# A change to a kernel

A Trainium2 kernel in Tile. Each change is traced through the code before it is run; then its result is given, and at the end why.

## The inputs

From the reference program:

~~~python
D_MODEL = 1024
BATCH = 1
SEQ = 512
DEPTH = 2
HEAD_DIM = 64
BLOCK = 128
A_Q_HEADS = 8
A_KV_HEADS = 2
A_WINDOW = 128
B_Q_HEADS = 8
B_KV_HEADS = 2
CMP_LEN = 32
CMP_STRIDE = 16
CMP_HIDDEN = 128
SLC_LEN = 64
N_SLC = 16
N_LOCAL_SLC = 2
B_WINDOW = 512
D_FF = 2816
CONV_WIDTH = 3
ROPE_THETA = 10000.0
EPS = 1e-6
TINY = 1e-30
A_WIDTH = A_Q_HEADS * HEAD_DIM
A_KV_WIDTH = A_KV_HEADS * HEAD_DIM
B_WIDTH = B_Q_HEADS * HEAD_DIM
B_KV_WIDTH = B_KV_HEADS * HEAD_DIM
N_NSA_GATES = 3 * B_Q_HEADS
IN_SIZES = (A_WIDTH, A_KV_WIDTH, A_KV_WIDTH,
            B_WIDTH, B_KV_WIDTH, B_KV_WIDTH, B_KV_WIDTH, B_KV_WIDTH, B_KV_WIDTH, B_KV_WIDTH,
            N_NSA_GATES, D_MODEL, D_MODEL)
IN_COLS = sum(IN_SIZES)
SSM_HEAD_DIM = 64
SSM_HEADS = D_MODEL // SSM_HEAD_DIM
SSM_WIDTH = SSM_HEADS * SSM_HEAD_DIM
SSM_GROUPS = 2
SSM_STATE = 128
SSM_CONV = 7
SSM_CHUNK = 128
ATTN_HEAD_DIM = 64
ATTN_HEADS = D_MODEL // ATTN_HEAD_DIM
ATTN_KV_HEADS = ATTN_HEADS // 4
WINDOW = 128
def setup_inputs(seed=0):
    out = dict(first_inputs(seed))
    for name, value in second_inputs(seed + 1).items():
        if name != "x":
            out[name + "_2"] = value
    return out
def setup_inputs(seed=0):
    import zlib
    import numpy as np
    out = dict(_drawn_inputs(seed))
    spreads = {}
    factors = {'cmp_b1': 3.645,
     'ffn_conv_b': 4.15,
     'conv_b_2': 8.0,
     'd_skip_2': 2.67,
     'attn_sink_2': 8.0,
     'ffn_conv_b_2': 8.0,
     'rel_bias_2': 2.743}
    for name, (base, spread) in spreads.items():
        noise = np.random.default_rng([zlib.crc32(name.encode()), seed]).standard_normal(out[name].shape)
        drawn = base * np.exp(spread * noise) if base else spread * noise
        out[name] = __import__('jax').numpy.asarray(drawn.astype(out[name].dtype))
    for name, factor in factors.items():
        out[name] = (out[name] * factor).astype(out[name].dtype)
    return out
~~~

## The kernel

This version passes the check below. Parts that the changes do not touch are left out, as marked.

~~~python
import math
from contextlib import ExitStack
import numpy as np
import concourse.bass as bass
import concourse.tile as tile
from concourse import mybir
from concourse._compat import with_exitstack
F32 = mybir.dt.float32
F32R = mybir.dt.float32r
I32 = mybir.dt.int32
AF = mybir.ActivationFunctionType
OP = mybir.AluOpType
AX = mybir.AxisListType
T = 512
D = 1024
KT = 8
# ... lines 17 to 19 left out
NSLOT = 66
# ... lines 21 to 198 left out
def trunk_kernel(ctx: ExitStack, tc: tile.TileContext, xT, positions, wts, cst_d, oh_d, rb_d, cw1_d,
# ... lines 200 to 203 left out
    V, A, G, PE = nc.vector, nc.scalar, nc.gpsimd, nc.tensor
    cpool = ctx.enter_context(tc.tile_pool(name="cpool", bufs=1))
    ppool = ctx.enter_context(tc.tile_pool(name="ppool", bufs=2))
    wpool = ctx.enter_context(tc.tile_pool(name="wpool", bufs=4))
    dpool = ctx.enter_context(tc.tile_pool(name="dpool", bufs=1, space=bass.MemoryType.DRAM))
    psum = ctx.enter_context(tc.tile_pool(name="psum", bufs=1, space=bass.MemoryType.PSUM))
    pools = {}
    def big(name, dt=F32):
        return pools["t"].tile([128, T], dt, tag="t", name=name)
    def small(n, name, bufs=2):
        return pools["s"].tile([128, n], F32, tag=name, name=name, bufs=bufs)
    banks, held = list(range(8)), {}
    def bank(name, hold=False):
        b = banks.pop(0)
        t = psum.tile([128, T], F32, tag=f"b{b}", name=name)
        if hold:
            held[id(t)] = (b, t)
        else:
            banks.append(b)
        return t
    def free(t):
        banks.append(held.pop(id(t))[0])
    busy = {"act": False}
    class Stream:
# ... lines 228 to 237 left out
        def load(self, upto):
            while self.loaded < min(upto, NCHUNK):
                c = self.loaded
                r = wpool.tile([128, CH * 128], F32, tag="raw", name="wraw", bufs=4)
# ... lines 242 to 244 left out
        def conv(self, upto, later=False):
            while self.conved < min(upto, NCHUNK):
                c = self.conved
                r = self.raw.pop(c)
                h = wpool.tile([128, CH * 128], F32R, tag="wh", name="wh", bufs=4)
                lo = wpool.tile([128, CH * 128], F32R, tag="wl", name="wl", bufs=4)
                if BYV[c]:
                    self.subs.append((lo, r, h))
                else:
                    A.activation(lo, r, AF.Copy, scale=-1.0)
                    G.dma_start(out=lo, in_=wts[c], accum_op=OP.add)
                if busy["act"] and not BYV[c]:
                    G.tensor_copy(h, r)
                else:
                    A.activation(h, r, AF.Copy)
# ... lines 260 to 264 left out
        def defer(self, n, fn):
            self.later.append((self.t + n, fn))
# ... lines 267 to 275 left out
        def next(self, key):
# ... lines 277 to 284 left out
            s = slice(128 * i, 128 * i + 128)
# ... lines 286 to 299 left out
    def load_x(x=None, m=None):
        x = [] if x is None else x
        for i in range(KT) if m is None else (m,):
            t = big("x")
            nc.sync.dma_start(t, resid["d"][:, i, :])
            x.append(t)
        return x
    def store_x(x, name):
        d = dpool.tile([128, KT, T], F32, name=name)
# ... lines 309 to 312 left out
    def load_params(kind, l):
        n, src = (NP1, prm1_d) if kind == 1 else (NP2, prm2_d)
        t = ppool.tile([128, max(NP1, NP2)], F32, tag="prm", name="prm")
        nc.sync.dma_start(t[:, :n], src[l])
        prm[kind, l] = t
    load_params(1, 0)
    cst = cpool.tile([128, NCST], F32, name="cst")
    def C(name):
        o, n = _CS[name]
        return cst[:, o:o + n]
    ident = C("ident")
    ones = cpool.tile([128, 128], F32, name="ones")
    V.memset(ones, 1.0)
    epst = cpool.tile([128, 1], F32, name="epst")
    V.memset(epst, EPS)
    def split(h, lo, src, eng_l=None, scale=None):
        if scale is None:
            A.activation(h, src, AF.Copy)
            (eng_l or V).tensor_sub(lo, src, h.bitcast(F32))
        else:
            A.activation(h, src, AF.Identity, bias=0.0, scale=scale)
            V.scalar_tensor_tensor(lo, src, scale, h.bitcast(F32), op0=OP.mult, op1=OP.subtract)
    class Squares:
# ... lines 336 to 340 left out
        def square(self, src, scale=1.0):
            q = big("sq")
            A.activation(q, src, AF.Square, scale=scale)
            return q
        def add(self, src, scale=1.0):
            self.take(self.square(src, scale))
        def take(self, q):
            if self.i < 2 or (self.late and self.i == self.n - 1):
                self.p.append(q)
# ... lines 350 to 355 left out
        def sums(self, upto):
            if self.stat is None:
                self.stat = bank("stat", True)
                self.done = 0
            for a in range(self.done, upto):
                for j in range(4):
                    PE.matmul(self.stat[:, 128 * a + j:128 * a + j + 1], self.p[a][:, 128 * j:128 * j + 128],
                              ones[:, 0:1], start=True, stop=True)
            self.done = upto
    def rstd_a(sq, n, act=False):
        sq.sums(len(sq.p))
        ps = sq.stat
        v = small(4, "var")
        V.tensor_reduce(v, ps[:, 0:128 * len(sq.p)].rearrange("p (a j) -> p j a", j=128)[:, 0:4, :], AX.X, OP.add)
        free(ps)
        r4 = small(4, "rs")
        if act:
            A.activation(v, v, AF.Sqrt, bias=epst, scale=1.0 / n)
            V.reciprocal(r4, v)
            return r4
        t4 = small(4, "rt")
        V.tensor_scalar(v, v, 1.0 / n, EPS, op0=OP.mult, op1=OP.add)
        V.tensor_scalar(r4.bitcast(I32), v.bitcast(I32), -0.5, float(0x5F3759DF), op0=OP.mult, op1=OP.add)
        for _ in range(3):
            V.tensor_mul(t4, r4, r4)
            V.scalar_tensor_tensor(t4, t4, -0.5, v, op0=OP.mult, op1=OP.mult)
            V.scalar_tensor_tensor(r4, t4, 1.5, r4, op0=OP.add, op1=OP.mult)
        return r4
    def warm_sqrt():
        A.activation(small(1, "warm"), epst, AF.Sqrt)
    def keep_warm(n):
        t = bank("warm")
        for _ in range(n):
            PE.matmul(t[:, 0:128], ones, ones, start=True, stop=True)
    def spread(r4):
        pb = bank("statb", True)
        for j in range(4):
            PE.transpose(pb[:, 128 * j:128 * j + 128], r4[:, j:j + 1].to_broadcast([128, 128]), ident)
        return pb
    def rstd_b(r4, name="R"):
        R = big(name)
        pb = spread(r4)
# ... lines 398 to 402 left out
    class Tiles(list):
        rest = None
        def __init__(self):
            self.due = []
        def then(self, f):
            if self.rest is None:
                f()
            else:
                self.due.append(f)
    HA, HB = slice(0, T // 2), slice(T // 2, T)
    def mm3(acc, w, x, first, last, cs=None):
# ... lines 414 to 417 left out
        PE.matmul(acc, wh, xh, start=first, stop=False)
        PE.matmul(acc, wl, xh, start=False, stop=False)
        PE.matmul(acc, wh, xl, start=False, stop=last)
    def dense(keys, hs, evac):
        acc = bank("acc", True)
# ... lines 423 to 432 left out
    def dense_parts(keys, hs, cut, evacs):
        accs = [bank("acc", True) for _ in evacs]
        n = len(hs)
        for a, b in ((0, cut), (cut, n)):
            for acc, evac in zip(accs, evacs):
# ... lines 438 to 443 left out
    def dense_group(keys, hs, evacs, sq, store, x=None, after=None):
        accs = [bank("acc", True) for _ in range(4)]
        n = KT
        r4 = []
        if hs.rest is None:
# ... lines 449 to 454 left out
            r4.append(rstd_a(sq, D))
        else:
            c0 = W.t // CH
            ws = {}
            for k in range(n):
                for a, acc in enumerate(accs):
# ... lines 461 to 463 left out
                next(hs.rest, None)
            for k in range(n):
                for a, acc in enumerate(accs):
                    mm3(acc, ws.pop((k, a)), hs[k], k == 0, k == n - 1, HB)
                next(hs.rest, None)
                if k % 2 and k < n - 1:
                    W.release(c0 + k // 2)
            run(hs.rest)
            hs.rest = None
# ... lines 473 to 475 left out
            W.defer(3, lambda: r4.append(rstd_a(sq, D)))
        def finish():
            store["R"] = rstd_b(r4[0])
            late = [ev(acc) for acc, ev in zip(accs, evacs)]
# ... lines 480 to 486 left out
        W.defer(5 if r4 else 7, finish)
# ... lines 488 to 493 left out
    def prep(x, gcol, late=False):
        hs, sq = Tiles(), Squares(late=late)
        def f(m):
            h, lo = big("h", F32R), big("hl", F32R)
            split(h, lo, x[m], scale=gcol[:, m:m + 1])
            hs.append((h, lo))
# ... lines 500 to 519 left out
    def run_units(units, lags, fill, per, tail=0, prep=()):
# ... lines 521 to 525 left out
        while step < n + lags[-1] or pend:
# ... lines 527 to 529 left out
            for k in reversed(range(len(lags))):
                u = step - lags[k]
                if 0 <= u < n:
                    for d, f in units[u][k]() or []:
                        pend.setdefault(step + d, []).append(f)
# ... lines 535 to 542 left out
    LO, HI = slice(0, 64), slice(64, 128)
    def pieces_of(gen, n):
        return [lambda: next(gen, None)] * n
    def stack_q(X, h, get):
        r = get()
        rows, other = ((LO, HI), (HI, LO))[h % 2]
        X[h] = t = big("X", F32R)
        A.activation(t[rows], r[rows], AF.Copy)
        yield
        V.tensor_sub(t[other], r[rows], t[rows].bitcast(F32))
    def stack_k(K, g, get, move=V.tensor_copy):
        r = get()
        rows, other = ((LO, HI), (HI, LO))[g % 2]
        K[g] = h, lo = big("KH", F32R), big("KL", F32R)
        A.activation(h[rows], r[rows], AF.Copy)
        yield
        move(h[other], h[rows])
        yield
        V.tensor_sub(lo[rows], r[rows], h[rows].bitcast(F32))
        yield
        move(lo[other], lo[rows])
    def at(step, every, fns):
        return [(step + every * i, fn) for i, fn in enumerate(fns)]
    def scores(sp, w, X, K, i, k0):
        x = X[:, 128 * i:128 * i + 128]
        PE.matmul(sp[:, 0:w], x, K[0][:, k0:k0 + w], start=True, stop=False)
        PE.matmul(sp[:, 0:w], x, K[1][:, k0:k0 + w], start=False, stop=True)
    def head_units(h, score, ranges, order, vt, o, final):
        p, hd = {}, {}
        rows, other = ((LO, HI), (HI, LO))[h % 2]
        left = {i: sum(a <= i <= b for a, b in ranges.values()) for i in range(4)}
        def unit(j):
# ... lines 575 to 580 left out
            def Tt():
                pt = bank("pt", True)
                for n, i in enumerate(range(i0, i1 + 1)):
                    t, b0 = p[i]
                    PE.transpose(pt[:, 128 * n:128 * n + 128], t[:, 128 * (kb - b0):128 * (kb - b0) + 128], ident)
# ... lines 586 to 590 left out
                A.activation(th[:, 0:w], pt[:, 0:w], AF.Copy)
                u["t"] = th, tl
                def lower():
                    V.tensor_sub(tl[:, 0:w], pt[:, 0:w], th[:, 0:w].bitcast(F32))
                    free(pt)
                return [(0, lower)]
            def Vv():
                if j == 0:
                    hd["ps"] = bank("ops", True)
                for n, t in enumerate(u.pop("t")):
                    PE.matmul(hd["ps"][:, 128 * i0:128 * i0 + w], vt()[:, 128 * kb:128 * kb + 128], t[:, 0:w],
# ... lines 602 to 604 left out
                ps = hd.pop("ps")
                def shift():
                    if h % 2 == 0:
                        o["t"], o["of"] = big("ot"), big("of")
                    A.activation(o["of"][rows], ps[other], AF.Copy)
                def fold():
                    V.tensor_add(o["t"][rows], ps[rows], o["of"][rows])
                    free(ps)
# ... lines 613 to 617 left out
    def widen(o, den):
        o["f"] = wide = big("dw")
        A.activation(wide.rearrange("p (c d) -> p c d", c=8), den[:, :, None].to_broadcast([128, 8, 64]), AF.Copy)
    def spread_pair(o):
        wide = o.pop("f")
        pb = bank("dsp", True)
        for i in range(4):
            PE.transpose(pb[:, 128 * i:128 * i + 128], wide[:, 128 * i:128 * i + 128], ident)
# ... lines 626 to 630 left out
    def value_parts(pt, s, name):
        v = pt.rearrange("p (b s d) -> p b s d", b=4, s=2)[:, :, s, :]
        t = big(name, F32R)
        t4 = t.rearrange("p (b a d) -> p b a d", b=4, a=2)
        A.activation(t4[:, :, 0, :], v, AF.Copy)
# ... lines 636 to 640 left out
    def rope_tables():
# ... lines 642 to 646 left out
        V.tensor_scalar(ang, ang, C("invf"), None, op0=OP.mult)
        yield
        parts2pi = []
        rest = 2 * math.pi
        for bits in (8, 8, 8):
            e = math.frexp(rest)[1]
            c = math.floor(rest * 2.0 ** (bits - e)) / 2.0 ** (bits - e)
            parts2pi.append(c)
            rest -= c
        parts2pi.append(float(np.float32(rest)))
# ... lines 657 to 672 left out
        cs, sn = cpool.tile([128, T], F32, name="cosT"), cpool.tile([128, T], F32, name="sinT")
        A.activation(cs, neg, AF.Sin)
        A.activation(sn, ang, AF.Sin, scale=C("sign"))
        rope["cos"], rope["sin"] = cs, sn
    def layer1(l, x, hs, sq, gnext, side):
# ... lines 678 to 702 left out
        def swap(src):
            sw = big("swap")
            for b in range(4):
                o = b ^ 1
                nc.sync.dma_start(sw[32 * b:32 * b + 32, :], src[32 * o:32 * o + 32, :])
            return sw
        def rotate(src, sw, name):
            r = big(name)
            V.tensor_mul(r, src, rope["cos"])
            G.tensor_mul(sw, sw, rope["sin"])
            V.tensor_add(r, r, sw)
            return r
        def tokens(src, name):
            pt = bank("tok")
            for j in range(4):
                PE.transpose(pt[:, 128 * j:128 * j + 128], src[:, 128 * j:128 * j + 128], ident)
            return [value_parts(pt, s, name) for s in range(2)]
        cmp = {}
        def windows(src):
            out = []
            for g in range(2):
                t2 = big("t2")
                nc.sync.dma_start(t2[0:64, :], src[64 * g:64 * g + 64, :])
                nc.sync.dma_start(t2[64:128, 0:T - 1], src[64 * g:64 * g + 64, 1:T])
                out.append(t2)
            return out
        def add_pos(kv, t2):
            pos = pc("pos")[:, 16 * kv:16 * kv + 16]
            out = []
            for q in range(2):
                gt = big("gt").rearrange("p (i g n) -> p i g n", i=8, g=2)
                for g in range(2):
                    base = t2[g][:, 16 * q:16 * q + 1]
                    view = bass.AP(tensor=base.tensor, offset=base.offset, ap=[base.ap[0], [2, 8], [16, 31]])
                    V.tensor_tensor(gt[:, :, g, 0:31], view,
                                    pos[:, 8 * q:8 * q + 8][:, :, None].to_broadcast([128, 8, 31]), OP.add)
                out.append(gt)
            return out
        def hidden(kv, gt):
            ps = bank("hid")
            hid = ps[:, 0:64].rearrange("p (g n) -> p g n", g=2)[:, :, 0:31]
            for i in range(16):
                PE.matmul(hid, cw1[kv, i // 4][:, 128 * (i % 4):128 * (i % 4) + 128], gt[i // 8][:, i % 8, :, 0:31],
                          start=(i == 0), stop=(i == 15))
            b = pc("b1")[:, kv:kv + 1]
            xx = small(64, "cx").rearrange("p (g n) -> p g n", g=2)
            V.memset(xx, 0.0)
            V.tensor_scalar(xx[:, :, 0:31], hid, b, None, op0=OP.add)
            q = small(64, "cq").rearrange("p (g n) -> p g n", g=2)
# ... lines 752 to 754 left out
            A.activation(q, q, AF.Tanh, scale=math.sqrt(2.0 / math.pi))
            hg = small(64, "chg").rearrange("p (g n) -> p g n", g=2)
            V.scalar_tensor_tensor(hg, q, 1.0, xx, op0=OP.add, op1=OP.mult)
            cmp["hg", kv] = hg
            if kv:
                for g in range(2):
                    cmp["hrep", g] = small(128, "hrep")
                    V.tensor_copy(cmp["hrep", g].rearrange("p (r n) -> p r n", r=4),
                                  hg[:, g:g + 1, :].to_broadcast([128, 4, 32]))
        def hidden2(kv):
            hg = cmp.pop(("hg", kv))
            w2 = pc("w2")[:, 64 * kv:64 * kv + 64]
            po = bank("cmp")
            if kv == 0:
                kbd = small(128, "kbd")
                V.memset(kbd, 0.0)
                for rows in (LO, HI):
                    PE.matmul(po[rows, 0:64], w2, hg, start=True, stop=True)
                for g in range(2):
                    for r, rows in enumerate((LO, HI)):
                        c = 64 * g + 32 * r
                        V.tensor_scalar(kbd[rows, c:c + 32], po[rows, 32 * g:32 * g + 32], 0.5, None, op0=OP.mult)
                cmp["k"] = kbd
            else:
                vbd = big("vbd")
                V.memset(vbd, 0.0)
                for g in range(2):
                    PE.matmul(po[:, 64 * g:64 * g + 64], cmp.pop(("hrep", g)), w2, start=True, stop=True)
# ... lines 783 to 787 left out
        def cmp_scores(i):
            ps = bank("sc")
            for j in range(4):
                PE.matmul(ps[:, 64 * j:64 * j + 64], st[f"qb{j}"][:, 128 * i:128 * i + 128],
                          cmp["k"][:, 64 * (j // 2):64 * (j // 2) + 64], start=True, stop=True)
            sc = small(256, "csc", bufs=3)
            s3 = sc.rearrange("p (h n) -> p h n", h=8)
            m = C("cneg")[:, 32 * i:32 * i + 32]
            V.tensor_tensor(s3, ps[:, 0:256].rearrange("p (h n) -> p h n", h=8),
                            m[:, None, :].to_broadcast([128, 8, 32]), OP.add)
            def part1():
                mx = small(8, "cmx")
                V.tensor_reduce(mx, s3, AX.X, OP.max)
                V.tensor_tensor(s3, s3, mx[:, :, None].to_broadcast([128, 8, 32]), OP.subtract)
                A.activation(sc, sc, AF.Exp, scale=0.125)
            def part2():
                V.tensor_tensor(s3, s3, C("c01")[:, None, 32 * i:32 * i + 32].to_broadcast([128, 8, 32]), OP.mult)
                den = small(8, "cden")
# ... lines 806 to 809 left out
            def part3():
                den = cmp.pop(("den", i))
                V.tensor_mul(den, den, st["gate"][:, i, :, 0])
                V.tensor_tensor(s3, s3, den[:, :, None].to_broadcast([128, 8, 32]), OP.mult)
                cmp["p", i] = sc
            return [(0, part1), (1, part2), (2, part3)]
        def cmp_trans(i):
            if i % 2 == 0:
                cmp["pt", i // 2] = big("cpt")
            sc = cmp.pop(("p", i))
            pt = bank("cptp")
            for g in range(2):
                PE.transpose(pt[:, 128 * g:128 * g + 128], sc[:, 128 * g:128 * g + 128], ident)
            A.activation(cmp["pt", i // 2][:, 256 * (i % 2):256 * (i % 2) + 256], pt[:, 0:256], AF.Copy)
        X = {}
        def head(src, h):
            def get():
                r = src[h // 2]
                if h % 2:
                    src[h // 2] = None
# ... lines 830 to 881 left out
        def gates():
            pt = bank("gnt")
            gn = st.pop("gn")
            for j in range(4):
                PE.transpose(pt[:, 32 * j:32 * j + 32], gn[0:32, 128 * j:128 * j + 128], ident[0:32, 0:32])
            gt = small(96, "gate", bufs=2)
            g3 = gt.rearrange("p (i n) -> p i n", i=4)
            A.activation(g3, pt[:, 0:128].rearrange("p (i n) -> p i n", i=4)[:, :, 0:24], AF.Tanh, scale=0.5)
            V.tensor_scalar(gt, gt, 0.5, 0.5, op0=OP.mult, op1=OP.add)
            st["gate"] = gt.rearrange("p (i h b) -> p i h b", i=4, h=8)
        ta, tb, mx = {}, {}, {}
        def gate_evac(store, m):
            def f(acc):
                t = big("gx")
                V.tensor_mul(t, acc, st["R"])
                A.activation(t, t, AF.Tanh, scale=0.5)
# ... lines 898 to 907 left out
        nsink = small(8, "nsink")
        V.tensor_scalar(nsink, pc("sink"), -1.0, None, op0=OP.mult)
        def split_pair(ot, dst):
            h, lo = big("oh", F32R), big("ol", F32R)
            split(h, lo, ot, G)
            dst.append((h, lo))
        half = []
        def halves(name):
            if half:
                return half.pop()
            t = big(name)
            half.append(t[:, 256:512])
            return t[:, 0:256]
        def score_of(h, X, K, mask, k0, init, nm, den, last):
            def f(i):
# ... lines 923 to 925 left out
                sp = bank("sp")
# ... lines 927 to 929 left out
                p = big("p") if mask.shape[1] > 256 else halves("p")
                V.tensor_tensor_reduce(p[:, 0:w], sp[:, 0:w], mask[:, mask.shape[1] - w:], -0.125, init, OP.add, OP.min,
                                       nm[:, col:col + 1])
                A.activation(p[:, 0:w], p[:, 0:w], AF.Exp, bias=nm[:, col:col + 1], scale=-1.0,
# ... lines 934 to 941 left out
        for a in range(4):
            nm, den = small(8, "nm", bufs=8), small(8, "den", bufs=8)
            o = {}
            def fin(a=a, o=o, nm=nm, den=den):
                e4 = nsink[:, None, 2 * a:2 * a + 2].to_broadcast([128, 4, 2])
                sk = small(8, "sk")
                V.tensor_tensor(sk.rearrange("p (i h) -> p i h", i=4), nm.rearrange("p (i h) -> p i h", i=4), e4,
                                OP.subtract)
                A.activation(sk, sk, AF.Exp)
                def scale():
# ... lines 952 to 954 left out
                return [(2, scale), (5, lambda: spread_pair(o)), (6, lambda: factor_pair(o)),
                        (7, lambda: split_pair(o.pop("t"), oaT))]
            for e in range(2):
                h = 2 * a + e
                units += head_units(
                    h, score_of(h, X, kA, C("maskA"), lambda i: max(0, i - 1), nsink[:, h:h + 1], nm, den, True),
# ... lines 961 to 975 left out
        for a in range(4):
            acc = {}
            for br, (kk, vv) in enumerate((("s", vs), ("w", vw))):
                nm, den = small(8, "nm", bufs=8), small(8, "den", bufs=8)
# ... lines 980 to 990 left out
                def join(a, acc):
                    g = a // 2
                    pc_ = bank("oc")
                    for i in range(4):
                        PE.matmul(pc_[:, 128 * i:128 * i + 128],
                                  cmp["v"][:, 256 * g + 128 * (a % 2):256 * g + 128 * (a % 2) + 128],
                                  cmp["pt", i // 2][:, 256 * (i % 2) + 128 * g:256 * (i % 2) + 128 * g + 128],
# ... lines 998 to 1000 left out
                    G.tensor_add(t, t, acc[1].pop("t"))
                for e in range(2):
                    h = 2 * a + e
                    units += head_units(
                        h, score_of(h, X, kS[kk], C("maskC"), lambda i: 0, BIG, nm, den, br == 1),
# ... lines 1006 to 1012 left out
        def mixb_evac(m):
            def f(acc):
# ... lines 1015 to 1019 left out
                ms.append((h, lo))
# ... lines 1021 to 1029 left out
        def out_evac(acc):
            y = big("y")
            sq2.add(acc, 0.5)
            A.activation(y, acc, AF.Copy, scale=0.5)
            ys.append(y)
        def out_half(m, q, acc, cs):
            if cs is HA:
                ys.append(big("y"))
            A.activation(q[:, cs], acc[:, cs], AF.Square, scale=0.5)
            A.activation(ys[m][:, cs], acc[:, cs], AF.Copy, scale=0.5)
# ... lines 1040 to 1048 left out
        def conv(idx, name):
            def f(acc):
                u = big("u")
                V.tensor_mul(u, acc, st3["R"])
                def late():
                    c = big("c")
                    A.activation(c, u, AF.Identity, bias=cb[:, idx:idx + 1], scale=cw[:, 88 + idx:89 + idx])
# ... lines 1056 to 1085 left out
        def down(hf):
            xsr = Acts(acts, 11 * hf)
            kk = lambda k: ("ffn_w_down", l, (11 * hf + k) * 128)
            def ev(acc):
                if hf == 0:
                    y = big("y")
                    A.activation(y, acc, AF.Copy)
                    ys.append(y)
# ... lines 1094 to 1099 left out
            if hf:
                hs.clear()
                xn.extend(load_x())
            for m in range(KT - hf):
                run(dense(kk, xsr, ev))
            if hf:
                nxt.extend(seam(kk, xsr, 1, down_half, sq4, 5, xn, ys, pc("g4"), gnext()))
# ... lines 1107 to 1114 left out
    def product(acts, i, a, v):
        V.tensor_mul(a, a, v)
        yield
        h, lo = big("ah", F32R), big("al", F32R)
        A.activation(h, a, AF.Copy)
# ... lines 1120 to 1142 left out
    def seam(keys, src, tiles, evac, sq, when, x, ys, gcol, gnext):
        n = len(src)
# ... lines 1145 to 1147 left out
        stat = {id(HA): bank("stat", True), id(HB): bank("stat", True)}
        late = KT - tiles
        qs = []
        def sums(cs, a, t):
            for j in range(2):
                o = cs.start + 128 * j
                PE.matmul(stat[id(cs)][:, 2 * a + j:2 * a + j + 1], t[:, o:o + 128], ones[:, 0:1], start=True,
                          stop=True)
        def rstd_half(cs, between=None):
            ps = stat[id(cs)]
            v, r = small(4, "var"), small(4, "rs")
            V.tensor_reduce(v[:, 0:2], ps[:, 0:2 * tiles + 2].rearrange("p (a j) -> p j a", j=2), AX.X, OP.add)
            free(ps)
            A.activation(v[:, 0:2], v[:, 0:2], AF.Sqrt, bias=epst, scale=1.0 / D)
# ... lines 1162 to 1165 left out
        def spread_half(r):
            pb = bank("statb", True)
            for j in range(2):
                PE.transpose(pb[:, 128 * j:128 * j + 128], r[:, j:j + 1].to_broadcast([128, 128]), ident)
            return pb
        def halves(cs, R):
            for m in range(KT + 1):
# ... lines 1173 to 1176 left out
                if m:
                    if cs is HA:
                        hs.append((big("h", F32R), big("hl", F32R)))
                    h, lo = hs[m - 1]
                    split(h[:, cs], lo[:, cs], x[m - 1][:, cs], scale=gnext[:, m - 1:m])
                    if cs is HB:
                        qs.append(sqn.square(x[m - 1]))
# ... lines 1184 to 1189 left out
        for t in range(tiles):
            acc = bank("acc", True)
            for k in range(n):
                chunk.append(W.t // CH)
                ws.append(W.next(keys(k)))
                W.holding = True
                mm3(acc, ws[-1], src[k], k == 0, k == n - 1, HA)
# ... lines 1197 to 1205 left out
        for i in range(tiles * n):
            t, k = divmod(i, n)
            if k == 0:
                acc = bank("acc", True)
            mm3(acc, ws[i], src[k], k == 0, k == n - 1, HB)
# ... lines 1211 to 1224 left out
        def rest():
# ... lines 1226 to 1236 left out
            run(first)
            yield
            run_some(second, 2)
            yield
            for _ in second:
                yield
        hs.rest = rest()
        return hs, sqn
    bias_d = dpool.tile([16, 128, T], F32, name="bias_d")
    def bias_table():
        oh = big("oh")
        nc.sync.dma_start(oh[0:33, :], oh_d)
        rb = small(16, "rb", bufs=2)
        nc.sync.dma_start(rb[0:32, :], rb_d)
        V.memset(rb[32:33, :], NEG)
        yield
        ps = bank("btab")
        PE.matmul(ps[0:16, :], rb[0:33, :], oh[0:33, :], start=True, stop=True)
        tb_ = big("btab")
        V.tensor_copy(tb_[0:16, :], ps[0:16, :])
        for h in range(16):
            nc.sync.dma_start(bias_d[h], tb_[h:h + 1, None, :].to_broadcast([1, 128, T]))
# ... lines 1259 to 1268 stand in the diff
            o, n = P2[name]
            return P[:, o:o + n]
        hs.then(lambda x=x: store_x(x, f"xs{l}"))
        win = key("w_in_2", l)
        st = {}
        cw, cb = pc("cw"), pc("cb")
        def conv_evac(idx, name, wait=1, then=None):
            def f(acc):
                u = big("u")
                V.tensor_mul(u, acc, st["R"])
                def late():
                    c = big("c")
                    A.activation(c, u, AF.Identity, bias=cb[:, idx:idx + 1], scale=cw[:, 36 + idx:37 + idx])
                    t = big("ct")
                    A.activation(t, u, AF.Copy, scale=cw[:, idx:idx + 1])
                    G.tensor_add(c[:, 3:T], c[:, 3:T], t[:, 0:T - 3])
                    def taps():
                        for k in (1, 2, 4, 5, 6):
                            d = k - 3
                            lo, hi = max(0, -d), min(T, T - d)
                            V.scalar_tensor_tensor(c[:, lo:hi], u[:, lo + d:hi + d],
                                                   cw[:, 12 * k + idx:12 * k + idx + 1], c[:, lo:hi], op0=OP.mult,
# ... lines 1291 to 1300 left out
        def raw_evac(name, scale=None):
            def f(acc):
                t = big(name)
                if scale is None:
                    V.tensor_mul(t, acc, st["R"])
                else:
                    V.scalar_tensor_tensor(t, acc, scale, st["R"], op0=OP.mult, op1=OP.mult)
# ... lines 1308 to 1315 left out
        def dt_all():
            pt = bank("dtt")
            d = st.pop("dt")
            for c in range(4):
                PE.transpose(pt[:, 32 * c:32 * c + 32], d[0:32, 128 * c:128 * c + 128], ident[0:32, 0:32])
            z = small(128, "dtz", bufs=1)
            V.tensor_tensor(z.rearrange("p (c h) -> p c h", c=4), pt[:, 0:128].rearrange("p (c h) -> p c h", c=4),
                            pc("dtb")[:, None, :].to_broadcast([128, 4, 32]), OP.add)
            e = small(128, "dte", bufs=1)
            V.scalar_tensor_tensor(e, z, -1.0, z, op0=OP.mult, op1=OP.min)
            al = small(32, "alog")
            A.activation(e, e, AF.Exp)
            A.activation(al, pc("alog"), AF.Exp)
            yield
            r = small(128, "dtr", bufs=1)
# ... lines 1331 to 1336 left out
            q = small(128, "dtq", bufs=1)
            V.tensor_scalar(q, r, 1.0 / 17, None, op0=OP.mult)
            yield
            for n in (15, 13, 11, 9, 7, 5, 3):
                V.scalar_tensor_tensor(q, q, 1.0 / n, r, op0=OP.add, op1=OP.mult)
                yield
            V.scalar_tensor_tensor(q, q, 1.0, e, op0=OP.add, op1=OP.mult)
            yield
            V.tensor_scalar(z, z, 0.0, None, op0=OP.max)
            dtt = small(128, "dt", bufs=1)
            V.scalar_tensor_tensor(dtt, q, 2.0, z, op0=OP.mult, op1=OP.add)
            yield
            V.tensor_scalar(al, al, -1.0, None, op0=OP.mult)
            adt = small(128, "adt", bufs=1)
            V.tensor_tensor(adt.rearrange("p (c h) -> p c h", c=4), dtt.rearrange("p (c h) -> p c h", c=4),
                            al[:, None, :].to_broadcast([128, 4, 32]), OP.mult)
            st["dtt"], st["adt"] = dtt, adt
        def decays():
            dtt, adt = st.pop("dtt"), st.pop("adt")
            ps = bank("dec")
            a3 = adt.rearrange("p (c h) -> p c h", c=4)
            for n, (mat, o) in enumerate(((C("le"), 0), (C("ge"), 16), (C("gt"), 0), (C("lt"), 16))):
                PE.matmul(ps[:, 64 * n:64 * n + 64], mat, a3[:, :, o:o + 16], start=True, stop=True)
            PE.matmul(ps[:, 256:384], ones, adt, start=True, stop=True)
# ... lines 1361 to 1371 stand in the diff
            for d in range(2):
                V.tensor_tensor(dt["w"][d], ex[:, 128 + 64 * d:192 + 64 * d].rearrange("p (c h) -> p c h", c=4),
                                dt["dt"][:, :, d, :], OP.mult)
            dt["cd"] = ex[:, 256:384].rearrange("p (c d h) -> p c d h", c=4, d=2)
        xtok, xdone = {}, set()
        def x_tokens(m, src):
            g, q = divmod(m, 4)
            pt = bank("xtp")
            for c in range(4):
                if (c, g) not in xtok:
                    xtok[c, g] = big("xtok")
                PE.transpose(pt[:, 128 * c:128 * c + 128], src[:, 128 * c:128 * c + 128], ident)
            for c in range(4):
                A.activation(xtok[c, g][:, 128 * q:128 * q + 128], pt[:, 128 * c:128 * c + 128], AF.Copy)
            xdone.add(m)
        btok = {}
        def b_tokens(g, src):
            pt = bank("btp")
            for c in range(4):
                PE.transpose(pt[:, 128 * c:128 * c + 128], src[:, 128 * c:128 * c + 128], ident)
            t = big("btok")
            A.activation(t, pt, AF.Copy)
            btok[g] = t
        def bc64(ap):
            return ap[:, :, None].to_broadcast([128, 8, 64])
        def v8(ap):
            return ap.rearrange("p (h d) -> p h d", h=8)
        def weighted(c, g, d):
            assert all(4 * g + q in xdone for q in range(4))
            xw = big("xw")
            G.tensor_tensor(v8(xw), v8(xtok[c, g]), bc64(dt["w"][d][:, c, 8 * g:8 * g + 8]), OP.mult)
# ... lines 1403 to 1413 left out
        sz = {}
        def z_evac(m):
            def f(acc):
# ... lines 1417 to 1421 left out
                sz[m] = t
# ... lines 1423 to 1428 left out
        def k_evac(m):
            def f(acc):
# ... lines 1431 to 1434 left out
                else:
                    p = []
                    kx.extend(pieces_of(stack_k(K, 1, lambda: kT[0], G.dma_start), 4))
                for i, fn in enumerate(p):
                    W.defer(1 + i, fn)
            return f
        f_z = Fill(chain(*[dense(win, hs, z_evac(m)) for m in range(KT)],
                         *[dense(win, hs, raw_evac(f"q{t}", 0.125)) for t in range(NQ, 8)],
                         *[dense(win, hs, k_evac(m)) for m in range(2)]))
        for m in range(8):
            st.pop(f"x{m}", None)
        def advance(prev, c, g, d, xw):
            ps = bank("stp")
            PE.matmul(ps, btok[g][:, 128 * c:128 * c + 128], xw, start=True, stop=True)
            new = big("state")
            if prev is None:
                A.activation(new, ps, AF.Copy)
            else:
                V.tensor_tensor(v8(new), v8(prev), bc64(dt["cd"][:, c, d, 8 * g:8 * g + 8]), OP.mult)
                V.tensor_add(new, new, ps)
            return new
        bwd = {(3, 0): None, (3, 1): None}
        def back_state(c, g, xw):
# ... lines 1458 to 1483 stand in the diff
                    u["xb"] = weighted(4 - c, 1, 1)
                xd = big("xd")
                G.tensor_tensor(v8(xd), v8(xtok[c, g]), bc64(pc("dsk")[:, 8 * g:8 * g + 8]), OP.mult)
                u["xd"] = xd
                u["m"] = [big("dm") for _ in range(2)]
# ... lines 1489 to 1509 stand in the diff
                for d, prev in ((0, fwd[g]), (1, bwd[c, g])):
                    if prev is None:
                        continue
                    po = bank("yo")
                    PE.matmul(po, CT[g][:, t0:t0 + 128], prev, start=True, stop=True)
                    t = big("yoff")
                    V.tensor_tensor(v8(t), v8(po), bc64(dt["e"][d][:, c, 8 * g:8 * g + 8]), OP.mult)
                    G.tensor_add(y, y, t)
                if "xb" in u:
                    back_state(4 - c, 1, u["xb"])
# ... lines 1520 to 1540 stand in the diff
                        sg.add(sz[4 * g + q])
                def norm_a():
                    st["r4", g] = rstd_a(st.pop(("sq", g)), 512)
                def norm_b():
                    st["Rg", g] = rstd_b(st.pop(("r4", g)), "Rg")
                def norm_c(q):
                    z = sz.pop(4 * g + q)
                    V.scalar_tensor_tensor(z, z, pc("sn")[:, 4 * g + q:4 * g + q + 1], st["Rg", g], op0=OP.mult,
                                           op1=OP.mult)
                    h, lo = big("sh", F32R), big("sl", F32R)
                    split(h, lo, z, G)
                    ysT[4 * g + q] = (h, lo)
# ... lines 1553 to 1565 stand in the diff
            if c == 2:
                units[0][0]()
        W.flush()
        BT, CT = [st.pop("B0"), st.pop("B1")], [st.pop("C0"), st.pop("C1")]
        for m in range(8):
            st.pop(f"x{m}", None)
        units[0] = (lambda: None,) + units[0][1:]
        run_units(units, (0, 1, 2, 3), f_z, 7.5, 4)
        f_z.finish()
        W.flush()
        vtok = {}
        def v_evac(m):
            def f(acc):
                t = big("v")
                V.tensor_mul(t, acc, st["R"])
                def tokens():
                    pt = bank("vtp")
                    for j in range(4):
                        PE.transpose(pt[:, 128 * j:128 * j + 128], t[:, 128 * j:128 * j + 128], ident)
                    for s in range(2):
                        vtok[2 * m + s] = value_parts(pt, s, "vtok")
                    if m == 1:
                        hs.clear()
# ... lines 1589 to 1598 left out
        nsink = small(16, "nsink2")
        V.tensor_scalar(nsink, pc("sink"), -1.0, None, op0=OP.mult)
        yaT = []
        bias = {}
        def load_bias(h):
            if h < 16:
                bias[h] = big("bias")
                nc.sync.dma_start(bias[h][:, 0:384], bass.AP(
                    tensor=bias_d.tensor, offset=bias_d.offset + h * 128 * T + 127, ap=[[T - 1, 128], [1, 384]]))
        bias["load"] = load_bias
# ... lines 1609 to 1611 left out
        pieces += rest + at(7, 1, kx)
        pieces += [p for g in (2, 3) for p in at(17 + 8 * (g - 2), 2, pieces_of(stack_k(K, g, lambda: kT[1], G.dma_start), 4))]
        pieces += [(14, lambda: busy.update(act=True))]
        units = []
        for a in range(8):
            nm, den = small(8, "nm", bufs=8), small(8, "den", bufs=8)
            o = {}
            def fin(a=a, o=o, nm=nm, den=den):
                sk = small(8, "sk")
                V.tensor_tensor(sk.rearrange("p (i h) -> p i h", i=4), nm.rearrange("p (i h) -> p i h", i=4),
                                nsink[:, None, 2 * a:2 * a + 2].to_broadcast([128, 4, 2]), OP.subtract)
                A.activation(sk, sk, AF.Exp)
                def scale():
# ... lines 1625 to 1627 left out
                def back():
                    h, lo = big("oh", F32R), big("ol", F32R)
                    split(h, lo, o.pop("t"), G)
                    yaT.append((h, lo))
                return [(2, scale), (5, lambda: spread_pair(o)), (6, lambda: factor_pair(o)), (6, back)]
            for e in range(2):
                h = 2 * a + e
                units += head_units(h, gqa_score(h, X, K, bias, nsink, nm, den),
# ... lines 1636 to 1656 left out
        def conv3(idx):
            def f(acc):
                u = big("u")
                V.tensor_mul(u, acc, st3["R"])
                def late():
                    c = big("c")
                    A.activation(c, u, AF.Identity, bias=fb[:, idx:idx + 1], scale=fw[:, 22 + idx:23 + idx])
# ... lines 1664 to 1721 left out
    def gqa_score(h, X, K, bias, nsink, nm, den):
        def f(i):
# ... lines 1724 to 1727 left out
            if i == 0 and h:
                bias.pop(h - 1)
                bias["load"](h + 1)
            sp = bank("sp")
# ... lines 1732 to 1735 left out
            V.tensor_tensor_reduce(p[:, 0:w], sp[:, 0:w], bias[h][:, o0:o0 + w], -1.0, nsink[:, h:h + 1], OP.add,
                                   OP.min, nm[:, col:col + 1])
            A.activation(p[:, 0:w], p[:, 0:w], AF.Exp, bias=nm[:, col:col + 1], scale=-1.0,
# ... lines 1739 to 1741 left out
    pools["t"] = ctx.enter_context(tc.tile_pool(name="tpool", bufs=NSLOT))
# ... lines 1743 to 1745 left out
    with tc.tile_pool(name="spool1", bufs=2) as pools["s"]:
# ... lines 1747 to 1764 left out
    with tc.tile_pool(name="spool2", bufs=2) as pools["s"]:
# ... lines 1766 to 1772 left out
    A = {k: np.asarray(v) for k, v in inputs.items()}
# ... lines 1774 to 1785 left out
def kernel(**inputs):
# ... lines 1787 to 1790 left out
    for name, a in _arrays(inputs).items():
        arrays[f"in_{name}"] = a
        args.append(nc.dram_tensor(f"in_{name}", a.shape, mybir.dt.from_np(a.dtype), kind="ExternalInput").ap())
    args.append(nc.dram_tensor("outT", (128, KT, T), F32, kind="ExternalOutput").ap())
# ... lines 1795 to 1799 left out
~~~

## The check

Each version is built for the chip and then run in the instruction-level simulator with its race detector on. The run must end, and the outputs must be finite and agree with the reference within bounds. A version can fail by a data race, a semaphore race, a deadlock, NaN or inf, wrong values, a read of memory that it has not written, or a refusal by the build. The simulator fills memory that was never written with NaN and refuses most reads of bytes that still belong to an earlier tile. Tile gives a tile its slot at its first write; tiles of one tag take their slots in the order in which the code first writes them, while other ready work may be reordered; a deadlock over slots is found when the kernel is built. The race detector takes semaphore waits and drains, with what follows from them, as order. Queue order serves between TensorE's matmuls and transposes, except in the row-tile case below; on another engine it does not order a compute instruction's write after an earlier compute instruction's read, whatever the distance. It also counts as data races, when nothing orders them, two engines on one PSUM bank and 32-partition quadrant, reads included; two matmuls from different row tiles of one tiling mode into one bank and quadrant; and two Pool instructions in which different Q7 cores both read or both write the same 16 partitions, the cores being counted from each operand's start partition. A wait on an engine's compute instruction covers its earlier compute instructions. Most reads of SBUF or PSUM bytes last written under another tensor's name are refused, padding included.

## Change 1, to the kernel above

~~~diff
--- before.py
+++ after.py
@@ -1259,10 +1259,12 @@
             yield
     masks = []
     def mask_tiles():
-        for name in ("gt", "lt"):
-            t = cpool.tile([128, 128], F32R, name=f"mask_{name}")
-            A.activation(t, C(name), AF.Copy)
-            masks.append(t)
+        half = cpool.tile([128, 128], F32, name="mask_half")
+        V.tensor_add(half, C("lt"), C("le"))
+        V.tensor_scalar(half, half, 0.5, None, op0=OP.mult)
+        twice = cpool.tile([128, 128], F32, name="mask_twice")
+        V.tensor_add(twice, C("le"), C("ge"))
+        masks.extend((half, twice))
     def layer2(l, x, hs, sq, gnext):
         P = prm[2, l]
         def pc(name):
@@ -1361,11 +1363,17 @@
             ex = small(384, "ex", bufs=1)
             A.activation(ex, ps[:, 0:384], AF.Exp)
             dt["dt"] = dtt.rearrange("p (c d h) -> p c d h", c=4, d=2)
-            ah = pools["s"].tile([128, 128], F32R, tag="adth", name="adth", bufs=1)
-            al = small(128, "adtl", bufs=1)
-            A.activation(ah, adt, AF.Copy)
-            V.tensor_sub(al, adt, ah.bitcast(F32))
-            dt["adt"] = [a.rearrange("p (c d h) -> p c d h", c=4, d=2) for a in (ah.bitcast(F32), al)]
+            nc_ = small(128, "ncum", bufs=1)
+            V.tensor_scalar(nc_, ps[:, 0:128], -1.0, None, op0=OP.mult)
+            dt["ncum"] = nc_.rearrange("p (d c h) -> p d c h", d=2, c=4)
+            PE.transpose(ps[:, 384:512], nc_, ident)
+            rows = small(128, "cumr", bufs=1)
+            V.tensor_copy(rows, ps[:, 384:512])
+            dt["rows"] = dpool.tile([128, 128], F32, name=f"cum_d{l}")
+            nc.sync.dma_start(dt["rows"], rows)
+            dd = small(64, "dtd", bufs=1)
+            dt["dd"] = dd.rearrange("p (c h) -> p c h", c=4)
+            V.tensor_tensor(dt["dd"], dt["dt"][:, :, 0, :], dt["dt"][:, :, 1, :], OP.subtract)
             dt["e"] = [ex[:, 64 * n:64 * n + 64].rearrange("p (c h) -> p c h", c=4) for n in (0, 1)]
             w = small(128, "dtw", bufs=1)
             dt["w"] = [w[:, 64 * d:64 * d + 64].rearrange("p (c h) -> p c h", c=4) for d in range(2)]
@@ -1458,26 +1466,33 @@
             bwd[c - 1, g] = advance(bwd[c, g], c, g, 1, xw)
         fwd = {0: None, 1: None}
         yt = {}
+        decay_rows = {}
+        def load_rows(c, g):
+            r = dt["rows"]
+            decay_rows[c, g] = [[], []]
+            for d in (1, 0):
+                for hb in range(2):
+                    t = big("cum")
+                    nc.sync.dma_start(t, bass.AP(tensor=r.tensor, ap=[[0, 128], [1, 512]],
+                                                 offset=r.offset + 128 * (64 * d + 16 * c + 8 * g + 4 * hb)))
+                    decay_rows[c, g][d].append(t)
+        def decay(out, src, c, h0):
+            for hh in range(4):
+                sl = slice(128 * hh, 128 * hh + 128)
+                A.activation(out[:, sl], src[:, sl], AF.Identity, scale=-1.0,
+                             bias=dt["ncum"][:, 0, c, h0 + hh:h0 + hh + 1])
         def chunk_group(c, g):
             u = {}
             t0 = 128 * c
             def S0():
-                u["am"] = []
-                for hb in range(2):
-                    h0 = 8 * g + 4 * hb
-                    am = []
-                    for part in dt["adt"]:
-                        t = big("adm", F32R)
-                        G.tensor_tensor(t.rearrange("p (h l) -> p h l", h=4),
-                                        C("le")[:, None, :].to_broadcast([128, 4, 128]),
-                                        part[:, c, 0, h0:h0 + 4][:, :, None].to_broadcast([128, 4, 128]), OP.mult)
-                        am.append((masks[0], t))
-                        t = big("adm", F32R)
-                        for hh in range(4):
-                            A.activation(t[:, 128 * hh:128 * hh + 128], C("ge"), AF.Copy,
-                                         scale=part[:, c, 1, h0 + hh:h0 + hh + 1])
-                        am.append((masks[1], t))
-                    u["am"].append(am)
+                if c < 3 or not g:
+                    load_rows(*((c + 1, g) if c < 3 else (0, 1)))
+                u["cum"], back = decay_rows.pop((c, g))
+                for hb, r in enumerate(back):
+                    r4 = r.rearrange("p (h l) -> p h l", h=4)
+                    n = dt["ncum"][:, 1, c, 8 * g + 4 * hb:8 * g + 4 * hb + 4]
+                    G.tensor_tensor(r4, n[:, :, None].to_broadcast([128, 4, 128]), r4, OP.subtract)
+                u["back"] = back
                 if c < 3:
                     u["xf"] = weighted(c, g, 0)
                 if g == 0 and c:
@@ -1489,21 +1504,24 @@
                 for hh in range(8):
                     h, sl = 8 * g + hh, slice(128 * (hh % 4), 128 * (hh % 4) + 128)
                     dm = u["m"][hh // 4]
-                    A.activation(dm[:, sl], C("le"), AF.Copy, scale=dt["dt"][:, c, 0, h:h + 1])
-                    V.scalar_tensor_tensor(dm[:, sl], C("ge"), dt["dt"][:, c, 1, h:h + 1], dm[:, sl], op0=OP.mult,
-                                           op1=OP.add)
+                    A.activation(dm[:, sl], masks[0], AF.Identity, bias=dt["dt"][:, c, 1, h:h + 1],
+                                 scale=dt["dd"][:, c, h:h + 1])
             def S():
                 pcb = bank("cb")
                 PE.matmul(pcb[:, 0:128], BT[g][:, t0:t0 + 128], CT[g][:, t0:t0 + 128], start=True, stop=True)
+                es = []
+                for hb, r in enumerate(u.pop("cum")):
+                    e = bank("dec")
+                    decay(e, r, c, 8 * g + 4 * hb)
+                    es.append(e)
+                V.tensor_mul(pcb[:, 128:256], pcb[:, 0:128], masks[1])
                 for dm in u["m"]:
                     d4 = dm.rearrange("p (h l) -> p h l", h=4)
-                    V.tensor_tensor(d4, d4, pcb[:, None, 0:128].to_broadcast([128, 4, 128]), OP.mult)
-                for dm, am in zip(u["m"], u.pop("am")):
-                    gp = bank("gp")
-                    for j, (mask, t) in enumerate(am):
-                        PE.matmul(gp, mask, t, start=(j == 0), stop=(j == 3))
-                    e = gp
-                    A.activation(e, gp, AF.Exp)
+                    V.tensor_tensor(d4, d4, pcb[:, None, 128:256].to_broadcast([128, 4, 128]), OP.mult)
+                for e, b in zip(es, u.pop("back")):
+                    V.tensor_tensor(e, e, b, OP.min)
+                    A.activation(e, e, AF.Exp)
+                for dm, e in zip(u["m"], es):
                     V.tensor_mul(dm, dm, e)
             def Tt():
                 y = u["xd"]
@@ -1520,21 +1538,19 @@
                 if c < 3:
                     fwd[g] = advance(fwd[g], c, g, 0, u["xf"])
             def Vv():
-                yp = bank("yp")
+                pt = bank("yt")
+                for q in range(4):
+                    PE.matmul(pt[:, 128 * q:128 * q + 128], u["xd"][:, 128 * q:128 * q + 128], ident, start=(q == 0),
+                              stop=False)
                 for hh in range(8):
-                    PE.matmul(yp[:, 64 * hh:64 * hh + 64], u["m"][hh // 4][:, 128 * (hh % 4):128 * (hh % 4) + 128],
-                              xtok[c, g][:, 64 * hh:64 * hh + 64], start=True, stop=True)
-                V.tensor_add(u["xd"], u["xd"], yp)
-                def back():
-                    pt = bank("ytp")
-                    for q in range(4):
-                        PE.transpose(pt[:, 128 * q:128 * q + 128], u["xd"][:, 128 * q:128 * q + 128], ident)
-                    yt[c, g] = pt
-                    for q in range(4):
-                        z = sz[4 * g + q]
-                        V.tensor_mul(z[:, t0:t0 + 128], z[:, t0:t0 + 128], pt[:, 128 * q:128 * q + 128])
+                    q, r = hh // 2, 64 * (hh % 2)
+                    PE.matmul(pt[r:r + 64, 128 * q:128 * q + 128], xtok[c, g][:, 64 * hh:64 * hh + 64],
+                              u["m"][hh // 4][:, 128 * (hh % 4):128 * (hh % 4) + 128], start=False, stop=(hh >= 6))
+                for q in range(4):
+                    z = sz[4 * g + q]
+                    V.tensor_mul(z[:, t0:t0 + 128], z[:, t0:t0 + 128], pt[:, 128 * q:128 * q + 128])
                 if c < 3:
-                    return [(2, back)]
+                    return None
                 def squares():
                     sg = st["sq", g] = Squares(4)
                     for q in range(4):
@@ -1553,13 +1569,14 @@
                 def norm_cs(at):
                     return [(at + q, lambda q=q: norm_c(q)) for q in range(4)]
                 if g:
-                    rest.extend([(1, back), (4, squares), (7, norm_a), (9, norm_b)] + norm_cs(10))
+                    rest.extend([(2, squares), (5, norm_a), (7, norm_b)] + norm_cs(8))
                     return []
                 rest.extend(norm_cs(2))
-                return [(2, back), (2, squares), (4, norm_a), (5, norm_b)]
+                return [(1, squares), (3, norm_a), (4, norm_b)]
             return (S0, S, Tt, Vv)
         ysT, rest = [None] * 8, []
         units = [chunk_group(c, g) for g in range(2) for c in range(4)]
+        load_rows(0, 0)
         for c in (3, 2, 1):
             f_z.step(12)
             back_state(c, 0, xws[3 - c])
~~~

### Trace

1. Hunks in order.
 - `mask_tiles`: two F32 `cpool` tiles, `half` and `twice`, replace the F32R copies of "gt" and "lt".
 - `decays`: `adth`/`adtl` go. `ncum`, `cumr` and `dtd` come, with a transpose into `ps[:, 384:512]` and DRAM tile `cum_d{l}`.
 - `load_rows`/`decay` are new, with four `big("cum")` per unit. S0 loses eight `adm` tiles.
 - S1 region: `dm` is built with one Identity activation per head.
 - S: banks "cb", "dec", "dec", a min, and an Exp in PSUM.
 - Vv: one bank "yt" accumulates the transposed `xd` and the products. The deferred `back` goes.
 - Delays of squares and norms are shortened, and `load_rows(0, 0)` is added before the loop.

2. Does `half`/`twice` reproduce the old `dm`? The old value was le·dt0 + ge·dt1: dt0 for s<l, dt1 for s>l, dt0+dt1 on the diagonal. `half` is 1, 0.5, 0 for s<l, s=l, s>l. `dd*half + dt1` gives dt0, (dt0+dt1)/2, dt1. `twice` = le+ge is 1 off the diagonal and 2 on it, multiplied into `pcb[:, 128:256]`. The product agrees.

3. Does the decay exponent agree? Old: masks "gt" and "lt" against le·a0 and ge·a1 gave the sum of a0 over s<k<=l, or of a1 over l<=k<s, and 0 on the diagonal. New: `ps[:, 0:64]` holds the inclusive prefix of a0 and `ps[:, 64:128]` the suffix of a1. `ncum` is their negative, viewed (d c h), matching `64 * n`. `decay` gives -(-cum0[l]) - cum0[s]. G gives `n - r4` = -cum1[s] + cum1[l]. With a<=0 (`al` is negated after Exp and `dtt` is a softplus), for s<l the first is <=0 and the second >=0, so min picks the forward one; s>l is the mirror. On the diagonal both are x-x = 0, since the transposed copy carries the same values. Exp never meets a large positive argument, because min precedes it.

4. Rounding: differences of cumulative sums cancel where the old masked sums did not. For a cum of some hundreds, an fp32 ulp is about 3e-5 absolute in the exponent, a relative error of that order on each decay. This is a small risk; the bounds are not stated.

5. Row addressing. `PE.transpose(ps[:, 384:512], nc_, ident)` puts row 64d+16c+h, column l. The offset is `128 * (64 * d + 16 * c + 8 * g + 4 * hb)` with 512 contiguous elements, i.e. four heads of 128. First trip d=1,c=0,g=0,hb=0: row 64. Middle trip d=0,c=2,g=0,hb=1: row 36. Last row, d=1,c=3,g=1,hb=1: row 124, elements 15872 to 16383 of 16384. It stays in bounds. The partition step 0 is on the DRAM source only, and the Trainium skill's DMA page says a source may repeat.

6. Who writes before whom? `rows` is written by V, sent to `cum_d{l}`, and read through `bass.AP(tensor=r.tensor...)`, the form with which `load_bias` reads `bias_d`. Both ends belong to a Tile DRAM tile, so the dependency is tracked. Is `dt["rows"]` set when `load_rows(0, 0)` runs? It needs `decays` already traced. `xws` is built with `weighted`, which reads `dt["w"]`, set in the same function; where these are called is left out. Nothing printed shows the order broken.

7. The key chain of `load_rows`. Units run g=0 c=0..3, then g=1. S0 of (0,0) runs at `if c == 2`, popping (0,0) and loading (1,0). (3,0) loads (0,1) through `not g`; (2,1) loads (3,1); (3,1) loads nothing. `units[0]` is then replaced by an empty S0, so no double pop. `decay_rows[c, g][d]` is indexed by d, so `u["cum"]` is d=0 and `back` is d=1. Correct.

8. Slots of tag "t". After a step the old code held eight `adm` for the unit just begun. Now it holds four for this unit and four prefetched: eight again. Only the four of `load_rows(0, 0)` come earlier, before the c=2 point that already carried eight. `xd` now ends in Vv instead of two steps later. No larger peak in this stretch is visible, so no slot cycle. Small tiles: -256 columns, +320, a growth of 256 bytes per partition.

9. PSUM in S. "cb", "dec", "dec" are three unheld banks, allocated and finished inside S, so three rotating banks suffice. `V.tensor_mul(pcb[:, 128:256], pcb[:, 0:128], masks[1])` has one PSUM input and writes fp32. `V.tensor_tensor(e, e, b, OP.min)` also has one PSUM input, `b` being SBUF. ScalarE writes e, V takes the min, ScalarE takes Exp, V reads it: one tile each, so Tile orders the engines on that bank. G touches only SBUF (`r4`, `ncum`), all from partition 0, so its cores keep to their own partitions.

10. Accumulation in Vv. `start=(q == 0)` with M=128: by the Trainium skill's PSUM page first_mm clears the bits of the whole 2 KiB bank over the written quadrants, here all four. Matmuls q=1..3 then find clear bits and overwrite, setting them. The eight head matmuls with `start=False` add on `pt[r:r + 64, 128q...]`, r=0 or 64. hh=0: q=0, rows 0-63; hh=5: q=2, rows 64-127; hh=7: q=3, rows 64-127. Channel 64·hh+d falls at q=hh//2, row 64(hh%2)+d, as in the transpose of `xd`. `xtok` as stationary and `dm` as moving gives the sum over s of x[s,d]·m[s,l], the old product transposed. Is `stop` missing for q=0..2 harmful? The same page says last_mm has no observable effect on hardware, and here hh=6 and hh=7, on rows 0-63 and 64-127, set `stop` before V reads the bank. All have K=128, so no row tiles differ and TensorE queue order serves.

11. Is `sz` ready now that z is touched in Vv instead of two steps later? (0,0) runs Vv at step 3. Three `f_z.step(12)` have given 36 fill steps plus up to 7.5 per unit step, against 32 for four `dense` of eight keys if a step is one key; `W.flush()` also intervenes. Group 1 begins at step 7, after about 77 against 64. The step size is left out; the margin looks adequate.

12. Norm timing. For (3,0), Vv at step 6: squares 7, `norm_a` 9, `norm_b` 10, after all four z products. For g=1, `rest` gives 2, 5, 7, then `norm_c` at 8..11; `norm_cs(2)` of g=0 uses `st["Rg", 0]` already made. `return None` is taken by `or []`. The order holds.

13. Operands: the per-head Identity takes [128,1] bias and scale, as the conv code does. `cst` sections "le", "ge", "lt" were read before as well; when `mask_tiles` runs against the load of `cst` is left out.

14. Weighing: no certain fault was found. The residual risks are rounding in step 4 and the hidden call order in steps 6 and 11. The riskiest new access is the accumulation of q=1..3 without start, closed by `start=(q == 0)` clearing the whole bank. The forecast is a pass.

Verdict before the run: it passes the check (chance of passing: 80 in 100).

### Result

The version passed the check.

## Why change 1 passed

A near version produced NaN or inf:

~~~text
NonfiniteError: dt.float32@cum_15212_set:[[512, 128], [1, 128]]_acted has 997 nonfinite elements, 6.085205078125%
~~~

From that version to this one:

~~~diff
--- before.py
+++ after.py
@@ -1477,8 +1477,9 @@
                                                  offset=r.offset + 128 * (64 * d + 16 * c + 8 * g + 4 * hb)))
                     decay_rows[c, g][d].append(t)
-        def decay(out, src, d, c, h0):
+        def decay(out, src, c, h0):
             for hh in range(4):
                 sl = slice(128 * hh, 128 * hh + 128)
-                A.activation(out[:, sl], src[:, sl], AF.Exp, scale=-1.0, bias=dt["ncum"][:, d, c, h0 + hh:h0 + hh + 1])
+                A.activation(out[:, sl], src[:, sl], AF.Identity, scale=-1.0,
+                             bias=dt["ncum"][:, 0, c, h0 + hh:h0 + hh + 1])
         def chunk_group(c, g):
             u = {}
@@ -1488,6 +1489,8 @@
                     load_rows(*((c + 1, g) if c < 3 else (0, 1)))
                 u["cum"], back = decay_rows.pop((c, g))
-                for hb in range(2):
-                    decay(back[hb], back[hb], 1, c, 8 * g + 4 * hb)
+                for hb, r in enumerate(back):
+                    r4 = r.rearrange("p (h l) -> p h l", h=4)
+                    n = dt["ncum"][:, 1, c, 8 * g + 4 * hb:8 * g + 4 * hb + 4]
+                    G.tensor_tensor(r4, n[:, :, None].to_broadcast([128, 4, 128]), r4, OP.subtract)
                 u["back"] = back
                 if c < 3:
@@ -1510,5 +1513,5 @@
                 for hb, r in enumerate(u.pop("cum")):
                     e = bank("dec")
-                    decay(e, r, 0, c, 8 * g + 4 * hb)
+                    decay(e, r, c, 8 * g + 4 * hb)
                     es.append(e)
                 V.tensor_mul(pcb[:, 128:256], pcb[:, 0:128], masks[1])
@@ -1516,6 +1519,8 @@
                     d4 = dm.rearrange("p (h l) -> p h l", h=4)
                     V.tensor_tensor(d4, d4, pcb[:, None, 128:256].to_broadcast([128, 4, 128]), OP.mult)
-                for dm, e, b in zip(u["m"], es, u.pop("back")):
+                for e, b in zip(es, u.pop("back")):
                     V.tensor_tensor(e, e, b, OP.min)
+                    A.activation(e, e, AF.Exp)
+                for dm, e in zip(u["m"], es):
                     V.tensor_mul(dm, dm, e)
             def Tt():
@@ -1541,5 +1546,5 @@
                     q, r = hh // 2, 64 * (hh % 2)
                     PE.matmul(pt[r:r + 64, 128 * q:128 * q + 128], xtok[c, g][:, 64 * hh:64 * hh + 64],
-                              u["m"][hh // 4][:, 128 * (hh % 4):128 * (hh % 4) + 128], start=False, stop=(hh == 7))
+                              u["m"][hh // 4][:, 128 * (hh % 4):128 * (hh % 4) + 128], start=False, stop=(hh >= 6))
                 for q in range(4):
                     z = sz[4 * g + q]
~~~

The likeliest place to break was the unwanted side of each decay. `n - r4` holds cum1[l]-cum1[s], which is positive and large for s<l, just as the forward difference is for s>l. The passing version keeps both as exponents: Identity with `scale=-1.0` for the forward one and a Pool subtract for the backward one. `V.tensor_tensor(e, e, b, OP.min)` then selects the non-positive one, and only after that does `A.activation(e, e, AF.Exp)` run.

The near version applied `AF.Exp` inside `decay` and took the minimum afterwards. Since Exp is monotone, the selected value is mathematically the same, but the discarded side had already overflowed. The message names a `cum` tile as `_acted`. Only `decay(back[hb], back[hb], 1, c, 8 * g + 4 * hb)` put Exp results in such a tile, because the forward call wrote a "dec" bank. Its pattern `[[512, 128], [1, 128]]` is one head slice of 16384 elements, and 997 of them is 6.085%. That these lie at s<l with exponents past the fp32 range is an inference from the code.

The rule that the message shows: an activation's result may not be nonfinite, even on the way. The near version's `stop=(hh == 7)` does not bear on this message. The message names a `cum` tile, not the bank "yt".

The trace in hindsight. The forecast was right. Step 3 decided it: it derived the sign of both differences and closed with "min precedes it", which is the ordering that the near version lacked. Recounted: the last row is 64+48+8+4 = 124, elements 15872 to 16383; the small tiles grow by 64 columns, 256 bytes; step 7's chain loads each of the eight units once; step 10's single bank clear and row map hold.

Step 1's "S1 region" is only a wrong name: there is no `S1`, and the `dm` activations stand in `S0`.

Step 6 (where `decays` is called), step 11 (what `f_z.step` advances) and step 13 (when `mask_tiles` runs) rested on left-out lines; the pass settles them for this build. It also settles step 4's rounding doubt for the inputs tested, and step 8's slots. A chip run is not run.

To carry over. When masked decay sums are replaced by differences of cumulative sums, work out the sign of each difference on both sides of the diagonal and check that the minimum is taken before Exp, since an overflow in the discarded half already fails a check on intermediates.
